# A change to a kernel

A Trainium2 kernel in raw Bass. Each change is traced through the code before it is run; then its result is given, and at the end why.

## The inputs

From the reference program:

~~~python
D_MODEL = 1024
BATCH = 1
SEQ = 512
DEPTH = 1
A_HEADS = 4
A_QK_DIM = 64
A_V_DIM = 128
A_WIDTH = A_HEADS * A_V_DIM
B_WIDTH = 512
B_CONV = 3
C_HEADDIM = 64
C_WIDTH = 512
C_HEADS = C_WIDTH // C_HEADDIM
C_GROUPS = 2
C_HPG = C_HEADS // C_GROUPS
C_STATE = 128
C_CONV = 4
C_CONV_CH = C_WIDTH + 2 * C_GROUPS * C_STATE
DT_MIN = 1e-3
DT_MAX = 1e-1
D_HEADS = 4
D_HEAD_DIM = 128
D_WIDTH = D_HEADS * D_HEAD_DIM
Q_BLOCK = 128
N_BRANCH = 4
BRANCH_WIDTH = 512
CHUNK = 64
D_FF = 2816
FFN_CONV = 3
EPS = 1e-6
NEG = -1e30
SPLITS = (A_HEADS * A_QK_DIM, A_HEADS * A_QK_DIM, A_WIDTH, A_WIDTH, A_HEADS, A_HEADS,
          B_WIDTH, B_WIDTH, B_WIDTH,
          C_WIDTH, C_CONV_CH, C_HEADS,
          D_WIDTH, D_WIDTH, D_WIDTH,
          N_BRANCH * D_MODEL)
P_IN = sum(SPLITS)
SPLIT_POINTS = tuple(int(v) for v in np.cumsum(SPLITS)[:-1])
kernel_name = 'hybrid_gated_mlstm_shortconv_ssd_stickbreak'
_drawn_inputs = setup_inputs
def setup_inputs(seed: int = 0) -> dict:
    key = jax.random.key(seed)
    ks = jax.random.split(key, 22)
    f32 = jnp.float32
    def nrm(k, shape, scale):
        return jax.random.normal(k, shape, f32) * scale
    def gain(k, shape):
        return 1.0 + 0.1 * jax.random.normal(k, shape, f32)
    dt0 = jnp.exp(jax.random.uniform(ks[9], (DEPTH, C_HEADS), f32, math.log(DT_MIN), math.log(DT_MAX)))
    return {
        'x': nrm(ks[0], (BATCH, SEQ, D_MODEL), 1.0),
        'mix_norm_g': gain(ks[1], (DEPTH, D_MODEL)),
        'w_in': nrm(ks[2], (DEPTH, D_MODEL, P_IN), D_MODEL ** -0.5),
        'a_igate_b': nrm(ks[3], (DEPTH, A_HEADS), 0.1),
        'a_fgate_b': jnp.linspace(3.0, 6.0, A_HEADS, dtype=f32)[None, :] + nrm(ks[4], (DEPTH, A_HEADS), 0.1),
        'a_norm_g': gain(ks[5], (DEPTH, A_WIDTH)),
        'b_conv_w': nrm(ks[6], (DEPTH, B_CONV, B_WIDTH), B_CONV ** -0.5),
        'c_conv_w': nrm(ks[7], (DEPTH, C_CONV, C_CONV_CH), C_CONV ** -0.5),
        'c_conv_b': nrm(ks[8], (DEPTH, C_CONV_CH), 0.02),
        'c_dt_bias': jnp.log(jnp.expm1(dt0)),
        'c_a_log': jnp.log(jax.random.uniform(ks[10], (DEPTH, C_HEADS), f32, 1.0, 16.0)),
        'c_d_skip': gain(ks[11], (DEPTH, C_HEADS)),
        'c_norm_g': gain(ks[12], (DEPTH, C_WIDTH)),
        'w_lift': nrm(ks[13], (DEPTH, N_BRANCH, BRANCH_WIDTH, D_MODEL), BRANCH_WIDTH ** -0.5),
        'w_out': nrm(ks[14], (DEPTH, D_MODEL, D_MODEL), D_MODEL ** -0.5),
        'ffn_norm_g': gain(ks[15], (DEPTH, D_MODEL)),
        'w_up': nrm(ks[16], (DEPTH, D_MODEL, 2 * D_FF), D_MODEL ** -0.5),
        'ffn_conv_w': nrm(ks[17], (DEPTH, FFN_CONV, 2 * D_FF), FFN_CONV ** -0.5),
        'ffn_conv_b': nrm(ks[18], (DEPTH, 2 * D_FF), 0.02),
        'w_down': nrm(ks[19], (DEPTH, D_FF, D_MODEL), D_FF ** -0.5),
        'final_norm_g': gain(ks[20], (D_MODEL,)),
    }
def setup_inputs(seed=0):
    import zlib
    import numpy as np
    out = dict(_drawn_inputs(seed))
    spreads = {}
    factors = {'a_igate_b': 8.0, 'c_conv_b': 5.022, 'ffn_conv_b': 4.88}
    for name, (base, spread) in spreads.items():
        noise = np.random.default_rng([zlib.crc32(name.encode()), seed]).standard_normal(out[name].shape)
        drawn = base * np.exp(spread * noise) if base else spread * noise
        out[name] = jnp.asarray(drawn.astype(out[name].dtype))
    for name, factor in factors.items():
        out[name] = (out[name] * factor).astype(out[name].dtype)
    return out
~~~

## The kernel

This version passes the check below. Parts that the changes do not touch are left out, as marked.

~~~python
from contextlib import ExitStack
import numpy as np
import concourse.bass as bass
from concourse import mybir
ALU = mybir.AluOpType
ACT = mybir.ActivationFunctionType
F32 = mybir.dt.float32
F32R = mybir.dt.float32r
P = 128
T = 512
D = 1024
KD = D // P
FF = 2816
NFF = FF // P
NB = T // P
BLK_W = [T - P * j for j in range(NB)]
BLK_O = [sum(BLK_W[:j]) for j in range(NB)]
PACK = sum(BLK_W)
# ... lines 19 to 24 left out
A_HEADS, C_HEADS, D_HEADS = 4, 8, 4
A_SCALE = 64 ** -0.5
D_SCALE = 128 ** -0.5
PRODUCTS = ("P1", "P5", "P6", "P3", "P7", "P2", "P4")
V_PRODUCTS = ("P1", "P2", "P5", "P3", "P6", "P7", "P4")
U_DQ, U_DK, U_V = 0, 4, 8
V_OF = {n: U_V + 2 * q for q, n in enumerate(V_PRODUCTS)}
U_SMALL = U_V + 2 * len(V_PRODUCTS)
SKIP = U_SMALL - U_V - 2
U_AQ, U_AK, U_AO, U_XBC = U_SMALL + 1, U_SMALL + 3, U_SMALL + 5, U_SMALL + 9
U_GL_D = U_XBC + 8
U_Z, U_B = U_GL_D + 12, U_GL_D + 16
# ... lines 37 to 47 left out
D_AT = [U_SMALL + 4 * h for h in range(D_HEADS)]
# ... lines 49 to 55 left out
V_BCW, V_CCW, V_CCB, V_CNG, V_DSK = 28, 40, 72, 80, 84
V_FCW = 88
N_VEC = V_FCW + 4 * 2 * NFF
def front_tiles():
    made = {}
    for u in range(U_OUT):
        n, who = 1, "dve"
        if U_V <= u < U_SMALL:
            n = 0
        elif U_AO <= u < U_AO + 4 or U_Z <= u < U_Z + 4:
# ... lines 66 to 71 left out
def build(nc, w_stream, w_quad, v_quad, xT, vecs, rowsm, finrow, out_tok):
    made = front_tiles()
    first_tile, order = {}, []
    counts = {"dve": 0, "act": 0}
    for u in range(U_OUT):
        first_tile[u] = len(order)
        n, who = made[u]
        for _ in range(n):
            counts[who] += 1
            order.append((who, counts[who]))
    PEEL = 4
    for u in range(U_OUT, U_UP + PEEL):
        first_tile[u] = len(order)
        counts["dve"] += 1
        order.append(("dve", counts["dve"]))
    TILES0, DVE0 = len(order), counts["dve"]
    BANK0 = 3 - first_tile[U_OUT]
    bank_of = [o % 8 if o < 8 else o % 3 if o < first_tile[U_OUT] else (o + BANK0) % 4 for o in range(TILES0)]
# ... lines 90 to 94 left out
    def at(name, shape, dt, offset):
        return nc.alloc_sbuf_tensor_at(name, shape, dt, offset=offset)
    class Map:
        def __init__(self, offset):
            self.at = offset
        def put(self, name, shape, dt=F32):
            size = 4 * int(np.prod(shape[1:]))
            t = at(name, shape, dt, self.at)
            self.at += (size + 31) // 32 * 32
            return t
# ... lines 105 to 117 left out
    vec = m.put("vec", [P, N_VEC])
    fcw = vec[:, V_FCW:N_VEC].rearrange("p (t c) -> p t c", c=4)
# ... lines 120 to 123 left out
    m.at = base + (m.at - base + LINE - 1) // LINE * LINE
    y_hi0 = m.put("y_hi0", [P, 4, T], F32R)
    y_lo0 = m.put("y_lo0", [P, 4, T], F32R)
    G0 = m.at
    merged = m.put("merged", [P, KD, T])
    gate = m.put("gate", [P, 2, T])
    m.at = G0 + 3 * 4 * 4 * T
    t0 = m.put("t0", [P, PACK])
    sp_lo = at("sp_lo", [P, PACK], F32R, m.at)
    t1 = m.put("t1", [P, PACK])
    A0 = m.at
# ... lines 135 to 137 left out
    C0 = m.at
    zy = m.put("zy", [P, 4, T])
    xbc = m.put("xbc", [P, 8, T])
    stg = m.put("stg", [P, 2, T])
    nmb = m.put("nmb", [P, T])
    enb = m.put("enb", [P, T])
    m.at += 4 * T
    Y1 = m.at
    y_hi1 = m.put("y_hi1", [P, 4, T], F32R)
    y_lo1 = m.put("y_lo1", [P, 4, T], F32R)
    assert m.at <= 229344, m.at
    y_hi, y_lo = (y_hi0, y_hi1), (y_lo0, y_lo1)
    g = Map(G0)
    dq, dk, dv = (g.put(n, [P, 4, T]) for n in ("dq", "dk", "dv"))
    sq1 = at("sq1", [P, KD, T], F32, base + 3 * RING * 4096)
    x_in = at("x_in", [P, KD, T], F32, C0 + 4 * 4 * T)
    s_hi = y_lo1[:, 3, :]
    s_lo = at("s_lo", [P, T], F32R, C0 + 13 * 4 * T)
    aq = at("aq", [P, A_HEADS // 2, T], F32, C0)
    sc_0 = at("sc_0", [P, 2 * T], F32, C0 + 2 * 4 * T)
    sc_1 = at("sc_1", [P, T], F32, C0 + 16 * 4 * T)
    assert C0 + 17 * 4 * T <= Y1
    g = Map(Y1)
    negm = g.put("negm", [P, T])
    g_sp = g.put("g_sp", [40, T])
    g_ab = g.put("g_ab", [40, T])
    g_x = g.put("g_x", [40, T])
    g_row = g.put("g_row", [P, T])
    g_nm = g.put("g_nm", [4, 2, T])
    g_i = g.put("g_i", [4, T])
    g = Map(C0 + 4 * 4 * T)
# ... lines 169 to 175 stand in the diff
    xdt = g.put("xdt", [P, NB, T])
    cbm = g.put("cbm", [P, PACK])
    abc = g.put("abc", [P, PACK])
    assert g.at <= C0
    g = Map(G0 - 8 * 4 * T)
    f_cv = g.put("f_cv", [P, 2, 2, T])
    f_si = g.put("f_si", [P, T])
    F0 = G0 - 8 * 4 * T
    p_hi = g.put("p_hi", [P, N_PLAIN, T], F32R)
    p_lo = g.put("p_lo", [P, N_PLAIN, T], F32R)
    TURNED = g.at
    def quarter(name, dt=F32):
        return g.put(name, [P, N_PAIR, 2 * P], dt)
    A11_AT = g.at
    a11_hi, a11_lo = quarter("a11_hi", F32R), quarter("a11_lo", F32R)
    a12_hi, a12_lo = quarter("a12_hi", F32R), quarter("a12_lo", F32R)
    A22_AT = g.at
    a22, a5, s2, s4 = (quarter(n) for n in ("a22", "a5", "s2", "s4"))
    assert g.at <= Y1 - 3 * 4 * T
    g.at = Y1 - 3 * 4 * T
# ... lines 196 to 200 left out
    s3 = at("s3", [P, N_PAIR, 2 * P], F32, S3_AT)
    QB = N_PAIR * 2 * P * 4
    def low(name, offset):
        return at(name, [P, N_PAIR, 2 * P], F32R, offset)
# ... lines 205 to 208 left out
    wr = at("wr", [P, RING, 1024], F32, Y1)
    wr2 = at("wr2", [P, RING, 1024], F32, F0 + 5 * 4 * T + QB)
    assert F0 + 5 * 4 * T + QB + 16384 <= A11_AT
    SPLIT = [(a5, h5, l5), (s2, h2, l2), (s4, h4, l4), (s3, h3, l3), (a22, h22, l22)]
    x1 = at("x1", [P, KD, T], F32, C0 + 5 * 4 * T)
    assert TURNED + KD * 4 * T <= C0 + 5 * 4 * T
    x2 = at("x2", [P, NB, D], F32, base + 3 * RING * 4096)
    fin_bc = at("fin_bc", [P, D], F32, F0 + 2 * 4 * T)
    x1_turned = at("x1_turned", [P, KD, T], F32, TURNED)
    wv = at("wv", [P, 2, 1024], F32, A0 + 6 * 4 * T)
    wv2 = at("wv2", [P, 2, 1024], F32, C0)
    def v_op(name, dt, offset):
        return at(name, [P, 4, 2 * P], dt, offset)
# ... lines 222 to 228 left out
    xg, st = at("xg", [P, NB, T], F32, base), f_ac
    GB = [ctx.enter_context(nc.psum_tensor(f"gb{i}", [P, T], F32)) for i in range(4)]
    X = [ctx.enter_context(nc.psum_tensor(f"xb{i}", [P, T], F32)) for i in range(4)]
    DOWN_PS = X + [GB[(TILES0 + BANK0 + q) % 4] for q in range(4)]
    Q11, Q12, Q21, Q22 = range(4)
    V_B, V_C, V_A = (X[1], X[2]), (X[3], X[0]), (GB[0], GB[1])
# ... lines 235 to 238 left out
    OPERAND = {"P1": (a11_hi, a11_lo, B_PS), "P5": (h5, l5, C_PS), "P6": (h2, l2, B_PS), "P3": (h4, l4, C_PS),
# ... lines 240 to 242 left out
    scr_a = nc.dram_tensor("scr_a", [8, PACK], F32).ap()
    names = """raw0 raw1 raw2 raw3 in0 in1 in2 in3 in4 in5 in6 in7 head0_0 head1_0 head0_1 head1_1 head0_2 head1_2 head_hi head_lo vec_loaded vec_rest rsm_loaded built filled masks masks_r
        hi_ready lo_ready unit_done psum_read_dve psum_read_act act_own dve_own
# ... lines 246 to 248 left out
        v_gained v_put d_scores d_masked d_soft_in d_soft d_sp_hi d_sp_lo d_suffix d_expo d_weights d_out d_hi d_lo
        g_sel g_sum g_split g_log g_rows g_en g_trans g_cols rows_out a_out
        a_nm a_en a_arg a_dec a_scores a_shared a_kept a_w a_wsum a_whi a_wlo a_sqhi a_sqlo a_numden a_h a_sq a_sum a_rstd a_y a_hi a_lo
        b_hi b_lo x_tap z_made
# ... lines 253 to 256 left out
    S = {n: ctx.enter_context(nc.semaphore(n)) for n in names}
# ... lines 258 to 262 left out
    def gain(v, k):
        return vec[:, v + k:v + k + 1]
# ... lines 265 to 282 left out
    def _(sp):
# ... lines 284 to 296 left out
        sp.dma_start(vec[:, V_BCW:], vecs[:, V_BCW:]).then_inc(S["vec_rest"], 16)
        def load(n):
            before = n - RING
            if before >= U_V + 2:
                before += SKIP
            elif before >= U_V:
                before += V_OF["P2"] - U_V
# ... lines 304 to 306 left out
        for n in range(RING, U_V):
# ... lines 308 to 310 left out
        for n in range(U_V, U_V + 2):
# ... lines 312 to 314 left out
        for n in range(U_V + 2, FROM):
# ... lines 316 to 346 left out
    def _(pool):
# ... lines 348 to 352 left out
        for k in range(KD):
            pool.tensor_tensor(x_in[:, k, :], x_in[:, k, :], stg[:, 1, :], ALU.mult).then_inc(S["n1_xn"], 1)
# ... lines 355 to 369 left out
        pool.wait_ge(S["unit_done"], U_V)
# ... lines 371 to 373 left out
        pool.affine_select(out=negm[:], in_=negm[:], compare_op=ALU.is_ge, fill=NEG, base=-1,
                           pattern=[[1, T]], channel_multiplier=-1).then_inc(S["masks"], 1)
        for j in range(2):
            v_add(wv, j, Q22, "P5", "wr_t")
        for j in range(2):
            v_add(wv2, j, Q12, "P3", "wr2_t")
        for j in range(2):
            v_add(wv, j, Q21, "P6", "wr_t")
        pool.wait_ge(S["unit_done"], U_SMALL)
        pool.memset(g_row[:], 0.0).then_inc(S["masks"], 1)
        pool.wait_ge(S["unit_done"], U_SMALL + 1)
        pool.memset(g_one[:], 1.0).then_inc(S["masks"], 1)
        pool.wait_ge(S["g_rows"], 1)
        pool.wait_ge(S["g_en"], 1)
        pool.dma_start(scr.rearrange("(w h) t -> h w t", h=4), g_nm[:, :, :]).then_inc(S["rows_out"], 16)
        pool.dma_start(scr_a, a_run[32:40, :]).then_inc(S["a_out"], 16)
        pool.wait_ge(S["rows_out"], 16)
        pool.wait_ge(S["a_out"], 16)
# ... lines 392 to 397 stand in the diff
            pool.dma_start(enb[:], scr[4 + h:5 + h, :].to_broadcast([P, T])).then_inc(S["a_en"], 16)
        for h in range(C_HEADS):
            if h:
                pool.wait_ge(S["c_arg"], 4 * h)
            else:
                pool.wait_ge(S["a_y"], 2 * A_HEADS)
            pool.dma_start(abc[:], scr_a[h:h + 1, :].to_broadcast([P, PACK])).then_inc(S["c_abc"], 16)
        pool.wait_ge(S["c_lo"], 4)
        pool.dma_start(x1[:], xT).then_inc(S["x_again"], 16)
        pool.wait_ge(S["x1_out"], 16 * NB)
        pool.wait_ge(S["unit_done"], U_DOWN)
        pool.dma_start(x2[:], scr_x.rearrange("(b q) f -> q b f", b=NB)).then_inc(S["x1_back"], 16)
        pool.wait_ge(S["f_lo"], NFF)
        pool.wait_ge(S["f_a22"], N_PAIR)
        pool.dma_start(fin_bc[:], finrow.to_broadcast([P, D])).then_inc(S["fin_loaded"], 16)
        def add(tile, j, q, name, sem):
            pool.wait_ge(S["lo_ready"], U_OF[name] + j + 1)
            pool.dma_start(tile[:, j, :], w_quad[q, j], accum_op=ALU.add).then_inc(S[f"{sem}{j}"], 16)
        for name, q in (("P1", Q12), ("P5", Q22), ("P6", Q21)):
# ... lines 417 to 421 left out
    def _(pe):
# ... lines 423 to 433 left out
        def bank_free(o):
            before = [p for p in range(o) if bank_of[p] == bank_of[o]]
            if before:
                who, n = order[before[-1]]
                pe.wait_ge(S[f"psum_read_{who}"], n)
        def unit(u):
            o = first_tile[u]
# ... lines 441 to 459 left out
            else:
                ins = gemm(gb(o)[:, :], u % RING, 0, xg if u < U_V else xn, range(KD))
            ins.then_inc(S["unit_done"], 1)
        def v_step(name, kk, tau, first, last_):
            w_at = V_OF[name] + kk // 2
            cols = slice(HALF * (kk % 2), HALF * (kk % 2) + HALF)
            t = slice(tau * P, tau * P + P)
            if name == "P1":
                hi_, lo_ = xn_hi[:, kk, t], xn_lo[:, kk, t]
            elif name == "P2":
                hi_, lo_ = xn_hi[:, 4 + kk, t], xn_lo[:, 4 + kk, t]
            elif name == "P4":
                t = slice(2 * P + tau * P, 3 * P + tau * P)
                hi_, lo_ = xn_hi[:, 4 + kk, t], xn_lo[:, 4 + kk, t]
            else:
                _, h, l = V_SPLIT[("P5", "P3", "P6", "P7").index(name)]
                hi_, lo_ = h[:, kk, t], l[:, kk, t]
            ps = {"P2": V_A, "P5": V_C, "P3": V_C}.get(name, V_B)[tau]
            for q, (x, w) in enumerate(((hi_, w_hi), (hi_, w_lo), (lo_, w_hi))):
                ins = pe.matmul(ps[:, :], x, w[:, w_at % RING, cols], start=(first and q == 0),
                                stop=(last_ and q == 2), skip_group_check=True)
# ... lines 481 to 487 stand in the diff
                if name in ("P1", "P2", "P3"):
                    if name == "P3":
                        pe.wait_ge(S["s_lo"], 2)
                    for j in range(2):
                        pe.wait_ge(S["lo_ready"], u + j + 1)
                        for tau in range(2):
                            if name == "P3" and j == 0:
                                pe.wait_ge(S["v_put"], 3 + tau)
                            for kk in (2 * j, 2 * j + 1):
# ... lines 497 to 502 stand in the diff
                    if name == "P6" and tau == 0:
                        pe.wait_ge(S["v_put"], 2)
                    elif name == "P7":
                        pe.wait_ge(S["s_read"], 3 + tau)
                    elif name == "P4":
                        pe.wait_ge(S["s_read"], 5 + tau)
                    for kk in range(4):
                        if kk == 2 and tau == 0:
                            pe.wait_ge(S["lo_ready"], u + 2)
                        ins = v_step(name, kk, tau, fresh and kk == 0, kk == 3)
                        if kk == 1 and tau == 1:
                            ins.then_inc(S["unit_done"], 1)
                    ins.then_inc(S["unit_done" if tau else "o_part"], 1)
        pe.wait_ge(S["built"], 1)
        for _ in range(10):
            pe.matmul(X[3][:, 0:P], ones[:], ones[:], start=True, stop=True)
        def head(u, k, w, x, first, last_):
            return pe.matmul(GB[u][:, :], w[:, u, k * P:k * P + P], xg(k)[x], start=first, stop=last_)
# ... lines 521 to 533 left out
        for u in range(U_OUT):
# ... lines 535 to 538 left out
            if u == U_V - 1:
                pe.wait_ge(S["n1_rstd"], 1)
            if U_V <= u < U_SMALL:
                if u == U_V:
# ... lines 543 to 546 left out
            if u == 3:
# ... lines 548 to 551 left out
                pe.matmul(X[0][:, :], ones[:], stg[:, 0, :], start=True, stop=True).then_inc(S["n1_sum"], 1)
                gemm(GB[u][:, :], u, 4 * P, xg, range(4, KD), first=False).then_inc(S["unit_done"], 1)
            if u == U_SMALL + 1:
                pe.wait_ge(S["g_sel"], 1)
                pe.wait_ge(S["psum_read_dve"], order[first_tile[U_SMALL]][1])
# ... lines 557 to 574 left out
            if u - 4 in D_AT:
# ... lines 576 to 578 left out
                else:
                    pe.wait_ge(S["g_split"], 1)
                    pe.wait_ge(S["psum_read_dve"], order[first_tile[U_SMALL] - 1][1])
# ... lines 582 to 588 left out
            if u - 3 in D_AT:
# ... lines 590 to 593 left out
                for j in range(NB):
                    for jj in range(j, NB):
                        for part in (sp_hi, sp_lo):
                            ins = pe.matmul(X[j][:, P * (jj - j):BLK_W[j]], (tri_r if jj == j else ones_r)[:],
                                            part[:, blk(jj)], start=(jj == j and part is sp_hi),
                                            stop=(jj == NB - 1 and part is sp_lo), skip_group_check=True)
                    ins.then_inc(S["d_suffix"], 1)
            if u in A_PAIR:
                g = A_PAIR.index(u)
                if g == 0:
                    pe.wait_ge(S["d_expo"], 4)
                    pe.wait_ge(S["d_lo"], 4)
                    pe.wait_ge(S["psum_read_dve"], order[first_tile[U_AO] - 1][1])
# ... lines 607 to 618 left out
            if u - 2 in A_AT:
                h = A_AT.index(u - 2)
                pe.wait_ge(S["a_w"], h + 1)
                if h % 2 == 0:
                    pe.wait_ge(S["a_kept"], NB * (h // 2 + 1))
                for j in range(NB):
                    pe.matmul(X[0][:, j * P:T], av[:, j, h * P:h * P + P], t0[:, blk(j)], start=(j == 0),
                              stop=(j == NB - 1), skip_group_check=True)
                pe.wait_ge(S["a_wlo"], h + 1)
                pe.matmul(X[1][:, :], ones_r[:], s_hi, start=True, stop=False)
                ins = pe.matmul(X[1][:, :], ones_r[:], s_lo[:], start=False, stop=True)
                ins.then_inc(S["a_numden"], 1)
            if u - 4 in A_AT:
                h = A_AT.index(u - 4)
                pe.wait_ge(S["a_sqlo"], h + 1)
                if h == 0:
                    pe.wait_ge(S["d_lo"], 4)
                else:
                    pe.wait_ge(S["a_rstd"], h)
# ... lines 638 to 644 stand in the diff
                        ins = pe.transpose(X[b][:, c * P:c * P + P], xbc[:, c, b * P:b * P + P], ident[:])
                    ins.then_inc(S["c_trans"], 1)
            if u in (C_T + 1, C_Y[1] + 1):
                g = 0 if u == C_T + 1 else 1
                if g == 0:
                    pe.wait_ge(S["c_xdt"], 4)
                else:
                    pe.wait_ge(S["c_z"], 2)
                for j in range(NB):
                    ins = pe.matmul(X[j][:, 0:BLK_W[j]], xbc[:, 4 + g, j * P:j * P + P], xbc[:, 6 + g, j * P:T],
                                    start=True, stop=True)
                    ins.then_inc(S["c_cb"], 1)
            if u in C_Y:
                p = C_Y.index(u)
                pe.wait_ge(S["c_w"], 2 * p + 2)
                if p >= 2:
                    pe.wait_ge(S["c_z"], p - 1)
                for j in range(NB):
                    for q, tt in enumerate((t0, t1)):
# ... lines 664 to 671 left out
        for u in range(U_OUT, U_UP):
            pe.wait_ge(S["lo_ready"], u + 1)
            bank_free(first_tile[u])
            for k in range(KD):
                if u == U_OUT:
                    pe.wait_ge(S["merged_ready"], k + 1)
                ins = gemm(gb(first_tile[u])[:, :], u % RING, k * P, mg, [k], first=(k == 0), last_=(k == KD - 1))
            ins.then_inc(S["unit_done"], 1)
        for u in range(U_UP, U_UP + PEEL):
            pe.wait_ge(S["lo_ready"], u + 1)
            bank_free(first_tile[u])
            for k in range(KD):
# ... lines 684 to 688 left out
                ins = gemm(gb(first_tile[u])[:, :], u % RING, k * P, x1g, [k], first=(k == 0), last_=(k == KD - 1))
            ins.then_inc(S["unit_done"], 1)
        with pe.Fori(0, UPS // 4) as i:
            for q in range(4):
                pe.wait_ge(S["lo_ready"], U_UP + PEEL + 4 * i + q + 1)
                pe.wait_ge(S["psum_read_dve"], DVE0 - 3 + 4 * i + q)
# ... lines 695 to 702 left out
        for k in range(N_PLAIN):
            pe.wait_ge(S["lo_ready"], U_DOWN + k + 1)
            pe.wait_ge(S["f_lo"], k + 1)
            for n in PLAIN_ORDER:
                if k == 0 and n >= 4:
                    pe.wait_ge(S["psum_read_dve"], DVE0 + UPS - 4 + (n - 4) + 1)
# ... lines 709 to 712 left out
        def step(name, j, half, tau, first, last_):
            hi_, lo_, ps = OPERAND[name]
            r, p = (U_OF[name] + j) % RING, 2 * j + half
            for q, (x, w) in enumerate(((hi_, w_hi), (hi_, w_lo), (lo_, w_hi))):
                ins = pe.matmul(ps[tau][:, :], x[:, p, tau * P:tau * P + P], w[:, r, fh(half)],
# ... lines 718 to 720 left out
        for name in PRODUCTS:
            if name == "P1":
                pe.wait_ge(S["o_half"], 2)
            elif name == "P5":
# ... lines 725 to 740 left out
            fresh = name in ("P1", "P5", "P2")
# ... lines 742 to 765 left out
    def _(act):
        own = [0]
        EXP_LN, SIGMOID, SILU = "natural_log_exp_and_others", "sigmoid_and_others", "silu_and_others"
        loaded = [None]
        def table(name):
            if loaded[0] != name:
                act.preload_act_table_set(name)
                loaded[0] = name
# ... lines 774 to 782 left out
        def rstd(out, summed, n):
            table(EXP_LN)
            link(act.activation(out, summed, ACT.Ln, bias=cst[:, 1:2], scale=1.0 / n))
            return act.activation(out, out, ACT.Exp, scale=-0.5)
        act.dma_start(vec[:, 0:V_BCW], vecs[:, 0:V_BCW]).then_inc(S["vec_loaded"], 16)
        table(EXP_LN)
# ... lines 789 to 797 left out
        for k in range(KD):
            act.wait_ge(S[f"in{k}"], 16)
            act.activation(y_hi[k // 4][:, k % 4, :], x_in[:, k, :], ACT.Identity, scale=gain(V_MIX, k))\
                .then_inc(S["xg_hi"], 1)
            if k == 0:
                head(1, 0)
            elif k in (2, 3):
                head(0, k - 1)
                head(1, k - 1)
        for k in range(KD):
            if k in (0, 4):
                hi(2 + k // 4, 2 + k // 4, 0)
            square(k)
        act.wait_ge(S["built"], 3)
        def evac(u):
            if made[u][0] == 0:
                return
            o = first_tile[u]
            ps = gb(o)
            if U_AO <= u < U_AO + 4:
                table(SIGMOID)
                act.activation(ao[:, u - U_AO, :], ps[:, :], ACT.Sigmoid).then_inc(S["psum_read_act"], 1)
            elif U_Z <= u < U_Z + 4:
                if u == U_Z:
# ... lines 822 to 827 stand in the diff
                if c == 0:
# ... lines 829 to 844 stand in the diff
                    if n == 0:
                        act.wait_ge(S["d_lo"], 4)
                    q = (u - g) % 3
                    table(SIGMOID)
                    if 1 <= n < 5:
                        act.wait_ge(S["psum_read_dve"], order[first_tile[U_GL_D + 3 * (n - 1) + 2] + q][1])
                    elif n >= 5:
                        act.wait_ge(S["merged_put"], 2 * (n - 5) + q + 1)
                    act.activation(gate[:, q, :], ps[:, :], ACT.Sigmoid).then_inc(S["psum_read_act"], 1)
        def v_hi_of(u):
            act.wait_ge(S["unit_done"], u - RING + 1)
            name = V_PRODUCTS[(u - U_V) // 2]
            j = (u - U_V) % 2
            if name == "P2":
                act.wait_ge(S[f"raw{j}"], 16 * (U_V // RING))
                src = raw[:, j, :]
            elif name in ("P3", "P7"):
                act.wait_ge(*((S[f"in{2 + j}"], 32) if name == "P3" else (S[f"wr2_t{j}"], 16)))
                src = wv2[:, j, :]
            else:
                n = ("P1", "P5", "P6", "P4").index(name)
# ... lines 866 to 871 left out
        def v_copy(out, ps, sem, n):
            act.wait_ge(S[sem], n)
            act.activation(out, ps[:, :], ACT.Copy).then_inc(S["v_put"], 1)
        def values(u):
# ... lines 876 to 890 left out
            elif u == V_OF["P5"]:
                v_copy(av[:, 3, :], V_C[1], "unit_done", V_OF["P5"] + 2)
# ... lines 893 to 903 left out
        for u in range(U_OUT):
            if U_V <= u < U_SMALL:
                values(u)
                continue
            if U_V - RING <= u < U_V:
# ... lines 909 to 914 left out
            if u == 2:
                act.wait_ge(S["n1_sum"], 1)
                rstd(stg[:, 1, :], X[0][:, :], D).then_inc(S["n1_rstd"], 1)
            if s - 4 in D_AT:
                h = D_AT.index(s - 4)
                table(EXP_LN)
# ... lines 921 to 923 left out
            if 2 <= u < 2 + KD // 2:
                for k in (2 * u - 4, 2 * u - 3):
                    act.wait_ge(S["n1_xn"], k + 1)
                    act.activation(xn_hi[:, k, :], x_in[:, k, :], ACT.Identity, scale=gain(V_MIX, k))\
                        .then_inc(S["n1_hi"], 1)
            if u == U_V - 1:
                act.wait_ge(S["xn_ready"], KD)
                for k in range(KD):
                    act.activation(x_in[:, k, :], x_in[:, k, :], ACT.Identity, scale=gain(V_MIX, k))\
# ... lines 933 to 937 left out
            if s - 1 in D_AT:
                h = D_AT.index(s - 1)
                table(EXP_LN)
# ... lines 941 to 945 left out
                act.activation(t1[:], t1[:], ACT.Ln, bias=cst[:, 0:1]).then_inc(S["d_soft_in"], 1)
            if s - 2 in D_AT:
                h = D_AT.index(s - 2)
                act.wait_ge(S["d_soft"], h + 1)
                act.activation(sp_hi[:], t1[:], ACT.Copy).then_inc(S["d_sp_hi"], 1)
            if s == U_SMALL + 3:
                table(EXP_LN)
# ... lines 953 to 955 left out
                act.activation(g_ab[:], g_ab[:], ACT.Ln, bias=cst[0:40, 0:1]).then_inc(S["g_log"], 1)
                act.activation(rsm[32:40, 3:4], rsm[32:40, 2:3], ACT.Exp).then_inc(S["g_log"], 1)
            if s == U_SMALL + 8:
                table(EXP_LN)
# ... lines 960 to 974 left out
            if s - 2 in A_AT:
# ... lines 976 to 979 left out
                act.activation(s_hi, stg[:, 0, :], ACT.Copy).then_inc(S["a_whi"], 1)
            if s in A_AT:
                h = A_AT.index(s)
                table(EXP_LN)
                act.wait_ge(S["a_arg"], 4 * (h + 1))
                act.activation(t0[:], t0[:], ACT.Exp).then_inc(S["a_dec"], 1)
            if s - 5 in A_AT:
                h = A_AT.index(s - 5)
                table(EXP_LN)
                act.wait_ge(S["a_sum"], h + 1)
                link(act.activation(t1[:, T:2 * T], GB[3][:, :], ACT.Ln,
                                    bias=cst[:, 1:2], scale=1.0 / P))
# ... lines 992 to 996 left out
            if U_B <= s - 1 < U_B + 12 and (s - 1 - U_B) % 3 == 2:
                c = (s - 1 - U_B) // 3
                act.wait_ge(S["psum_read_dve"], order[first_tile[U_B + 3 * c + 2]][1])
                if c == 0:
                    act.wait_ge(S["unit_done"], U_GL_D + 12)
                act.activation(y_hi[0][:, c, :], stg[:, 1, :], ACT.Copy).then_inc(S["b_hi"], 1)
            if s in C_AT:
                h = C_AT.index(s)
                table(EXP_LN)
# ... lines 1006 to 1026 left out
        for k in range(KD):
# ... lines 1028 to 1030 left out
            act.wait_ge(S["psum_read_dve"], order[first_tile[u]][1])
            act.activation(x1g(k)[0], x1[:, k, :], ACT.Identity, scale=gain(V_FFN, k)).then_inc(S["wo_hi"], 1)
# ... lines 1033 to 1039 left out
        for q in range(PEEL):
# ... lines 1041 to 1045 left out
            else:
                table(EXP_LN)
# ... lines 1048 to 1051 left out
                table(SILU)
            act.wait_ge(S["psum_read_dve"], order[first_tile[u]][1])
            act.activation(f_cv[:, half, side, :], f_sq[:], ACT.Identity, bias=fcw[:, q, 3:4],
                           scale=fcw[:, q, 2:3]).then_inc(S["f_tap"], 1)
            if side == 1:
                act.wait_ge(S["f_conv"], q)
                act.activation(f_si[:], f_cv[:, half, 0, :], ACT.Silu).then_inc(S["f_silu"], 1)
# ... lines 1059 to 1065 left out
        def up(i, q, p=None):
# ... lines 1067 to 1069 left out
            act.wait_ge(S["psum_read_dve"], DVE0 + 4 * i + q + 1)
            act.activation(f_cv[:, half, side, :], f_sq[:], ACT.Identity,
                           bias=fcw[:, tile, 3:4], scale=fcw[:, tile, 2:3]).then_inc(S["f_tap"], 1)
            if side == 1:
                act.wait_ge(S["f_conv"], tile)
                act.activation(f_si[:], f_cv[:, half, 0, :], ACT.Silu).then_inc(S["f_silu"], 1)
# ... lines 1076 to 1100 left out
        def hi_of(name, j):
# ... lines 1102 to 1110 left out
            else:
                n = ("P1", "P5", "P6", "P4").index(name)
# ... lines 1113 to 1115 left out
        def square_early(tt):
# ... lines 1117 to 1121 left out
            link(act.activation(st[:, 4 * tt + 2:4 * tt + 3], st[:, 4 * tt:4 * tt + 1], ACT.Identity,
                                bias=cst[:, 1:2], scale=1.0 / D))
        own_sq = [0]
        split_hi(0)
        for name in PRODUCTS:
# ... lines 1127 to 1130 left out
            elif name == "P3":
                split_hi(3)
                act.wait_ge(S["unit_done"], U_OF["P5"] + RING)
# ... lines 1134 to 1139 left out
            if name == "P2":
                square_early(0)
                square_early(1)
                table(EXP_LN)
# ... lines 1144 to 1148 left out
        for tt in range(NB - 1):
# ... lines 1150 to 1153 left out
            link(act.activation(st[:, 4 * tt + 3:4 * tt + 4], st[:, 4 * tt + 1:4 * tt + 2], ACT.Ln,
                                bias=st[:, 4 * tt + 2:4 * tt + 3], scale=1.0 / D))
            scale(tt)
            act.activation(x2[:, tt, fh(1)], xg[:, tt, :], ACT.Identity, scale=st[:, 4 * tt + 3:4 * tt + 4])\
                .then_inc(S["o_fin1"], 1)
        lc = 4 * (NB - 1)
        for n in range(2):
# ... lines 1161 to 1164 left out
            if n == 0:
                link(act.activation(st[:, lc + 5:lc + 6], st[:, lc + 1:lc + 2], ACT.Identity,
                                    bias=st[:, lc + 2:lc + 3], scale=1.0 / D))
            else:
                link(act.activation(st[:, lc + 3:lc + 4], st[:, lc + 4:lc + 5], ACT.Ln,
                                    bias=st[:, lc + 5:lc + 6], scale=1.0 / D))
        scale(NB - 1)
        for n in (2, 3):
            act.activation(x2[:, NB - 1, piece(n)], xg[:, NB - 1, 256 * (n - 2):256 * (n - 2) + 256], ACT.Identity,
# ... lines 1174 to 1178 left out
    def _(dve):
# ... lines 1180 to 1220 left out
        dve.tensor_tensor(stg[:, 0, :], sq1[:, 0, :], sq1[:, 1, :], ALU.add).then_inc(S["n1_acc"], 1)
        def evac(u):
# ... lines 1223 to 1225 left out
            o = first_tile[u]
            ps = gb(o)
            def read(ins):
                ins.then_inc(S["psum_read_dve"], 1)
            if u < U_DK:
                if u == 0:
                    dve.wait_ge(S["n1_rstd"], 1)
                read(dve.scalar_tensor_tensor(out=dq[:, u, :], in0=ps[:, :], scalar=D_SCALE, in1=stg[:, 1, :],
                                              op0=ALU.mult, op1=ALU.mult))
            elif u < U_V:
                read(dve.tensor_tensor(dk[:, u - U_DK, :], ps[:, :], stg[:, 1, :], ALU.mult))
            elif u == U_SMALL:
                read(dve.tensor_copy(g_in[:], ps[:, :]))
            elif U_AQ <= u < U_AK:
                read(dve.tensor_scalar(aq[:, u - U_AQ, :], ps[:, :], A_SCALE, None, ALU.mult))
            elif U_AK <= u < U_AO:
                read(dve.tensor_copy(ak[:, u - U_AK, :], ps[:, :]))
            elif U_XBC <= u < U_XBC + 8:
# ... lines 1244 to 1250 stand in the diff
                    ins = dve.scalar_tensor_tensor(out=w[:, back:T], in0=ps[:, 0:T - back],
                                                   scalar=vec[:, tap:tap + 1], in1=w[:, back:T],
                                                   op0=ALU.mult, op1=ALU.add)
                    if back < 3:
                        link(ins)
                read(ins)
            elif U_B <= u < U_B + 12:
                c, what = (u - U_B) // 3, (u - U_B) % 3
                if what == 0:
                    if c == 0:
                        dve.wait_ge(S["a_numden"], 4)
                    read(dve.tensor_copy(stg[:, 0, :], ps[:, :]))
                elif what == 1:
                    if c == 0:
                        dve.wait_ge(S["a_sum"], 4)
                    dve.wait_ge(S["psum_read_dve"], order[o - 1][1])
                    ins = dve.tensor_tensor(stg[:, 0, :], ps[:, :], stg[:, 0, :], ALU.mult)
                    read(ins)
                    dve.wait_ge(S["psum_read_dve"], order[o][1])
# ... lines 1270 to 1272 left out
                    link(dve.tensor_scalar(stg[:, 1, :], stg[:, 0, :], vec[:, tap + 2:tap + 3], None, ALU.mult))
                    for back in (1, 2):
                        link(dve.scalar_tensor_tensor(out=stg[:, 1, back:T], in0=stg[:, 0, 0:T - back],
                                                      scalar=vec[:, tap + 2 - back:tap + 3 - back],
                                                      in1=stg[:, 1, back:T], op0=ALU.mult, op1=ALU.add))
                else:
                    read(dve.tensor_tensor(stg[:, 1, :], ps[:, :], stg[:, 1, :], ALU.mult))
            for g in GL:
                if g <= u < g + 12 and (u - g) % 3 == 2:
                    b = list(GL).index(g)
                    t = (u - g) // 3
                    for q in range(2):
                        k = 2 * t + q
                        dve.wait_ge(S["psum_read_act"], order[o - 2 + q][1])
                        gt = gate[:, q, :]
                        ps = gb(o + q)
                        if b == 0:
                            dve.tensor_tensor(merged[:, k, :], ps[:, :], gt, ALU.mult)\
                                .then_inc(S["psum_read_dve"], 1)
                        else:
                            dve.tensor_tensor(gt, ps[:, :], gt, ALU.mult).then_inc(S["psum_read_dve"], 1)
                            dve.wait_ge(S["psum_read_dve"], order[o + q][1])
# ... lines 1295 to 1298 left out
        def v_lo_of(u):
            name = V_PRODUCTS[(u - U_V) // 2]
            j = (u - U_V) % 2
# ... lines 1302 to 1357 left out
        for u in range(U_OUT):
            if U_V <= u < U_SMALL:
                if u == U_V:
                    values()
                continue
            if U_V - RING <= u < U_V:
# ... lines 1364 to 1369 left out
            if s - 4 in D_AT:
                h = D_AT.index(s - 4)
                for j in range(NB):
                    dve.wait_ge(S["d_suffix"], NB * h + j + 1)
# ... lines 1374 to 1390 left out
            if s - 2 in D_AT:
# ... lines 1392 to 1396 left out
                split_lo(sp_lo[:], t1[:], sp_hi[:]).then_inc(S["d_sp_lo"], 1)
# ... lines 1398 to 1401 left out
            if s == U_SMALL + 2:
# ... lines 1403 to 1405 left out
                ps = GB[3]
                link(dve.tensor_scalar(g_i[:], ps[0:4, :], rsm[0:4, 0:1], None, ALU.add))
                link(dve.tensor_scalar(g_x[0:4, :], ps[32:36, :], rsm[0:4, 1:2], -1.0, ALU.add, ALU.mult))
                dve.tensor_scalar(g_x[32:40, :], ps[64:72, :], rsm[32:40, 1:2], None, ALU.add)\
# ... lines 1410 to 1429 left out
                    if j < NB - 1:
                        link(ins)
                ins.then_inc(S["g_rows"], 1)
            if s == U_SMALL + 11:
                dve.wait_ge(S["g_trans"], 1)
                dve.tensor_copy(colT[:, :, :], GB[3][:, :].rearrange("p (b c) -> p b c", b=NB))\
                    .then_inc(S["g_cols"], 1)
                dve.wait_ge(S["g_cols"], 1)
            if s in A_AT:
                h = A_AT.index(s)
                dve.wait_ge(S["a_nm"], 16 * (h + 1))
                if h:
                    dve.wait_ge(S["a_numden"], h)
                else:
                    dve.wait_ge(S["d_weights"], 4)
                for j in range(NB):
                    dve.tensor_scalar(t0[:, blk(j)], nmb[:, j * P:T], colT[:, j, h:h + 1], 0.0, ALU.add,
                                      ALU.min).then_inc(S["a_arg"], 1)
# ... lines 1448 to 1455 stand in the diff
                    dve.tensor_tensor(t0[:, 0:BLK_O[2]], t0[:, 0:BLK_O[2]], sc_0[:, 0:BLK_O[2]], ALU.mult)
                    ins = dve.tensor_tensor(t0[:, BLK_O[2]:PACK], t0[:, BLK_O[2]:PACK],
                                            sc_1[:, 0:PACK - BLK_O[2]], ALU.mult)
                else:
                    for j in range(NB):
                        ins = dve.tensor_tensor(t0[:, blk(j)], t0[:, blk(j)], even_scores(j), ALU.mult)
                link(ins)
                for j in range(NB):
                    ins = dve.tensor_tensor(t0[:, diag(j)], t0[:, diag(j)], causal[:], ALU.mult)
                ins.then_inc(S["a_w"], 1)
                dve.wait_ge(S["a_w"], h + 1)
                link(dve.tensor_copy(stg[:, 0, 0:P], t0[:, 0:P]))
                link(dve.tensor_tensor(stg[:, 0, P:T], t0[:, P:T], t0[:, blk(1)], ALU.add))
                link(dve.tensor_tensor(stg[:, 0, 2 * P:T], stg[:, 0, 2 * P:T], t0[:, blk(2)], ALU.add))
                dve.tensor_tensor(stg[:, 0, 3 * P:T], stg[:, 0, 3 * P:T], t0[:, blk(3)], ALU.add)\
                    .then_inc(S["a_wsum"], 1)
            if s - 2 in A_AT:
                h = A_AT.index(s - 2)
                dve.wait_ge(S["a_whi"], h + 1)
                split_lo(s_lo[:], stg[:, 0, :], s_hi).then_inc(S["a_wlo"], 1)
# ... lines 1476 to 1492 left out
            if s - 5 in A_AT:
                h = A_AT.index(s - 5)
                dve.wait_ge(S["a_rstd"], h + 1)
                dve.wait_ge(S["psum_read_act"], order[first_tile[U_AO + 3]][1])
                dve.scalar_tensor_tensor(out=t1[:, 0:T], in0=t1[:, 0:T], scalar=vec[:, V_AG + h:V_AG + h + 1],
# ... lines 1498 to 1504 left out
            if U_B <= s - 1 < U_B + 12 and (s - 1 - U_B) % 3 == 2:
                c = (s - 1 - U_B) // 3
                dve.wait_ge(S["b_hi"], c + 1)
                split_lo(y_lo[0][:, c, :], stg[:, 1, :], y_hi[0][:, c, :]).then_inc(S["b_lo"], 1)
# ... lines 1509 to 1524 left out
                        own[0] += 1
            if s in C_AT:
                h = C_AT.index(s)
                tt = (t0, t1)[h % 2]
                dve.wait_ge(S["c_abc"], 16 * (h + 1))
                if h >= 2:
                    dve.wait_ge(S["c_y"], h // 2)
                for j in range(NB):
                    dve.tensor_scalar(tt[:, blk(j)], abc[:, blk(j)], colT[:, j, 64 + h:65 + h], 0.0,
                                      ALU.subtract, ALU.min).then_inc(S["c_arg"], 1)
            if s - 1 in C_AT:
                h = C_AT.index(s - 1)
                tt = (t0, t1)[h % 2]
                dve.wait_ge(S["c_dec"], h + 1)
                dve.wait_ge(S["dve_own"], own[0])
                dve.wait_ge(S["c_cbm"], NB * (h // 4 + 1))
                dve.tensor_tensor(tt[:], tt[:], cbm[:], ALU.mult).then_inc(S["c_w"], 1)
            if s - 1 in C_Y:
                p = C_Y.index(s - 1)
# ... lines 1544 to 1550 stand in the diff
                dve.wait_ge(S["c_z"], p + 1)
                dve.tensor_tensor(zy[:, p, :], zy[:, p, :], xs, ALU.mult).then_inc(S["c_fin"], 1)
            if s == C_SQ + 1:
                dve.wait_ge(S["c_sq"], 4)
                link(dve.tensor_tensor(t0[:, 0:T], t0[:, 0:T], t0[:, T:2 * T], ALU.add))
                link(dve.tensor_tensor(t0[:, 0:T], t0[:, 0:T], t1[:, 0:T], ALU.add))
                dve.tensor_tensor(t0[:, 0:T], t0[:, 0:T], t1[:, T:2 * T], ALU.add).then_inc(S["c_acc"], 1)
            if s == C_SQ + 4:
                dve.wait_ge(S["c_rstd"], 1)
                dve.wait_ge(S["c_fin"], 4)
                for c in range(4):
                    dve.scalar_tensor_tensor(out=zy[:, c, :], in0=zy[:, c, :],
                                             scalar=vec[:, V_CNG + c:V_CNG + c + 1], in1=t1[:, 0:T],
                                             op0=ALU.mult, op1=ALU.mult).then_inc(S["c_fin"], 1)
            if s == C_SQ + 5:
                for c in range(4):
                    dve.wait_ge(S["c_hi"], c + 1)
                    split_lo(y_lo[1][:, c, :], zy[:, c, :], y_hi[1][:, c, :]).then_inc(S["c_lo"], 1)
            for k in merged_at(s):
# ... lines 1570 to 1575 left out
        for k in range(KD):
            u = U_OUT + k
            dve.wait_ge(S["unit_done"], u + 1)
            dve.tensor_tensor(x1[:, k, :], gb(first_tile[u])[:, :], x1[:, k, :], ALU.add)\
                .then_inc(S["psum_read_dve"], 1)
            dve.wait_ge(S["psum_read_dve"], order[first_tile[u]][1])
# ... lines 1582 to 1588 left out
        for q in range(PEEL):
# ... lines 1590 to 1596 left out
            dve.tensor_tensor(f_sq[:], gb(first_tile[u])[:, :], f_rs[:], ALU.mult).then_inc(S["psum_read_dve"], 1)
            dve.wait_ge(S["psum_read_dve"], order[first_tile[u]][1])
# ... lines 1599 to 1611 left out
        def up(i, q, p=None):
            side, half = q % 2, q // 2
            tile, pair = PEEL + 4 * i + q, PEEL // 2 + 2 * i + half
            w, ps = f_cv[:, half, side, :], GB[(TILES0 + BANK0 + q) % 4]
            dve.wait_ge(S["unit_done"], U_UP + PEEL + 4 * i + q + 1)
            dve.wait_ge(S["f_conv"], tile)
            dve.tensor_tensor(f_sq[:], ps[:, :], f_rs[:], ALU.mult).then_inc(S["psum_read_dve"], 1)
# ... lines 1619 to 1671 left out
        def take(n, tt, h, sign, sem):
            ps = DOWN_PS[n]
            dve.tensor_tensor(x2[:, tt, fh(h)], x2[:, tt, fh(h)], ps[:, :], sign).then_inc(S[sem], 1)
# ... lines 1675 to 1700 left out
        for j in range(RING - 1):
            lo_of("P5", j)
        product_read("P1", B0, (0, 1), 0, ALU.add, "s_read", (S["o_half"], 2 * NB))
        lo_of("P5", 3)
# ... lines 1705 to 1707 left out
        product_read("P5", C0_, (2, 3), 1, ALU.subtract, "s_read", (S["s_read"], 8))
# ... lines 1709 to 1754 left out
def lay_out(inputs):
# ... lines 1756 to 1763 left out
    def put(u, w, width=P):
        for n in range(w.shape[1] // width):
            stream[u + n] = slabs(w[:, n * width:(n + 1) * width])
# ... lines 1767 to 1777 left out
    put(U_Z, cz); put(U_XBC, cx)
# ... lines 1779 to 1795 left out
    stream = np.concatenate([stream[:U_V], values[2], stream[U_SMALL:]])
# ... lines 1797 to 1805 left out
    vec = np.zeros((P, N_VEC), np.float32)
    vec[:, V_MIX:V_MIX + 8] = cols(f["mix_norm_g"])[:, :, 0]
    vec[:, V_FFN:V_FFN + 8] = cols(f["ffn_norm_g"])[:, :, 0]
    vec[:, V_FIN:V_FIN + 8] = cols(f["final_norm_g"])[:, :, 0]
    vec[:, V_AG:V_AG + 4] = cols(f["a_norm_g"])[:, :, 0]
    vec[:, V_BCW:V_BCW + 12] = cols(f["b_conv_w"][0]).reshape(P, 12)
    vec[:, V_CCW:V_CCW + 32] = cols(f["c_conv_w"][0]).reshape(P, 32)
    vec[:, V_CCB:V_CCB + 8] = cols(f["c_conv_b"])[:, :, 0]
    vec[:, V_CNG:V_CNG + 4] = cols(f["c_norm_g"])[:, :, 0]
    vec[:, V_DSK:V_DSK + 4] = cols(np.repeat(f["c_d_skip"], 64, axis=1))[:, :, 0]
# ... lines 1816 to 1818 left out
    vec[:, V_FCW:] = fc.reshape(P, -1)
# ... lines 1820 to 1826 left out
    return {"w_stream": stream, "w_quad": quad, "v_quad": values, "xT": xT, "vecs": vec, "rowsm": rows, "finrow": fin}
# ... lines 1828 to 1839 left out
~~~

## The check

Each version is built for the chip and then run in the instruction-level simulator with its race detector on. The run must end, and the outputs must be finite and agree with the reference within bounds. A version can fail by a data race, a semaphore race, a deadlock, NaN or inf, wrong values, a read of memory that it has not written, or a refusal by the build. The simulator fills memory that was never written with NaN and refuses most reads of bytes that still belong to an earlier tile.

## Change 1, to the kernel above

~~~diff
--- before.py
+++ after.py
@@ -169,7 +169,7 @@
     a_run = g.put("a_run", [40, PACK])
     g_one = g.put("g_one", [40, T])
     g_b = g.put("g_b", [40, T])
-    sp_hi = g.put("sp_hi", [P, PACK], F32R)
+    sp_hi = at("sp_hi", [P, PACK], F32R, C0 + 14 * 4 * T)
     g_in = g.put("g_in", [P, T])
     assert g.at <= C0 + 12 * 4 * T
     g = Map(A0)
@@ -392,6 +392,8 @@
         for h in range(A_HEADS):
             if h:
                 pool.wait_ge(S["a_arg"], 4 * h)
+            else:
+                pool.wait_ge(S["d_suffix"], NB * D_HEADS)
             pool.dma_start(nmb[:], scr[h:h + 1, :].to_broadcast([P, T])).then_inc(S["a_nm"], 16)
             if h:
                 pool.wait_ge(S["a_h"], h)
@@ -481,7 +483,7 @@
             return ins
         def values():
             pe.wait_ge(S["xn_ready"], KD)
-            pe.wait_ge(S["psum_read_dve"], order[first_tile[U_V - 1]][1])
+            pe.wait_ge(S["psum_read_dve"], order[first_tile[U_V - 3]][1])
             for name in V_PRODUCTS:
                 u = V_OF[name]
                 fresh = name in ("P1", "P2", "P5")
@@ -497,6 +499,8 @@
                                 ins = v_step(name, kk, tau, fresh and kk == 0, kk == 3)
                         ins.then_inc(S["unit_done"], 1)
                     continue
+                if name == "P5":
+                    pe.wait_ge(S["psum_read_dve"], order[first_tile[U_V - 1]][1])
                 pe.wait_ge(S["s_lo"], {"P5": 1, "P6": 3, "P7": 4, "P4": 4}[name])
                 pe.wait_ge(S["lo_ready"], u + 1)
                 for tau in range(2):
@@ -638,7 +642,7 @@
                 pe.matmul(GB[3][:, :], ones_r[:], s_hi, start=True, stop=False)
                 pe.matmul(GB[3][:, :], ones_r[:], s_lo[:], start=False, stop=True).then_inc(S["a_sum"], 1)
             if u == C_T:
-                pe.wait_ge(S["z_made"], 8)
+                pe.wait_ge(S["z_made"], 4)
                 pe.wait_ge(S["a_h"], 4)
                 for b in range(NB):
                     for c in range(4):
@@ -822,6 +826,10 @@
                     act.wait_ge(S["a_scores"], 2)
                     act.wait_ge(S["a_w"], A_HEADS)
                 table(SILU)
+                if u == U_Z:
+                    act.wait_ge(S["psum_read_dve"], order[first_tile[U_XBC + 7]][1])
+                b = 2 * (u - U_Z)
+                act.activation(xbc[:, b:b + 2, :], xbc[:, b:b + 2, :], ACT.Silu).then_inc(S["z_made"], 1)
                 act.activation(zy[:, u - U_Z, :], ps[:, :], ACT.Silu).then_inc(S["psum_read_act"], 1)
             elif U_XBC <= u < U_XBC + 8:
                 c = u - U_XBC
@@ -829,16 +837,8 @@
                     act.wait_ge(S["vec_rest"], 16)
                     act.wait_ge(S["a_out"], 16)
                     act.wait_ge(S["psum_read_dve"], order[first_tile[U_V] - 1][1])
-                if c >= 2:
-                    act.wait_ge(S["z_made"], c - 1)
-                table(SILU)
-                act.activation(stg[:, c % 2, :], ps[:, :], ACT.Identity, bias=vec[:, V_CCB + c:V_CCB + c + 1],
+                act.activation(xbc[:, c, :], ps[:, :], ACT.Identity, bias=vec[:, V_CCB + c:V_CCB + c + 1],
                                scale=vec[:, V_CCW + 4 * c + 3:V_CCW + 4 * c + 4]).then_inc(S["x_tap"], 1)
-                for b in (c - 1, c) if c == 7 else (c - 1,) if c else ():
-                    if b == 4:
-                        act.wait_ge(S["d_suffix"], NB * D_HEADS)
-                    act.wait_ge(S["psum_read_dve"], order[first_tile[U_XBC + b]][1])
-                    act.activation(xbc[:, b, :], stg[:, b % 2, :], ACT.Silu).then_inc(S["z_made"], 1)
             for g in GL:
                 if g <= u < g + 12 and (u - g) % 3 < 2:
                     n = list(GL).index(g) * 4 + (u - g) // 3
@@ -1244,7 +1244,7 @@
                 c = u - U_XBC
                 if c == 0:
                     dve.wait_ge(S["vec_rest"], 16)
-                w = stg[:, c % 2, :]
+                w = xbc[:, c, :]
                 dve.wait_ge(S["x_tap"], c + 1)
                 for back in (1, 2, 3):
                     tap = V_CCW + 4 * c + 3 - back
@@ -1448,8 +1448,6 @@
             if s - 1 in A_AT:
                 h = A_AT.index(s - 1)
                 dve.wait_ge(S["a_dec"], h + 1)
-                if h == 0:
-                    dve.wait_ge(S["z_made"], 8)
                 dve.wait_ge(S["a_scores"], h // 2 + 1)
                 dve.wait_ge(S["a_kept"], NB * (h // 2 + 1))
                 if h % 2:
@@ -1544,7 +1542,7 @@
                 dve.wait_ge(S["c_y"], p + 1)
                 xs = xbc[:, p, :]
                 if p == 0:
-                    dve.wait_ge(S["z_made"], 8)
+                    dve.wait_ge(S["z_made"], 4)
                     dve.wait_ge(S["psum_read_act"], order[first_tile[U_Z + 3]][1])
                 dve.scalar_tensor_tensor(out=xs, in0=xs, scalar=vec[:, V_DSK + p:V_DSK + p + 1],
                                          in1=X[p % 2][:, :], op0=ALU.mult, op1=ALU.add).then_inc(S["c_z"], 1)
~~~

### Trace

1. Hunks in order.
- `sp_hi` moves to `C0 + 14 * 4 * T`; `g_in` slides down in the `C0 + 4 * 4 * T` map.
- Pool's first `nmb` DMA gains a wait for `d_suffix` 16.
- PE `values()` waits for the read of unit U_V-3 instead of U_V-1; P5 gets the U_V-1 wait.
- PE at `C_T`: `z_made` 8 becomes 4.
- ACT: four two-slice Silu ops move into the `U_Z` evacuations, in place on `xbc`.
- ACT at `U_XBC`: Identity writes `xbc[:, c, :]` rather than `stg`; the Silu loop, its `z_made` waits and its `d_suffix` wait go.
- DVE taps work on `xbc[:, c, :]`.
- DVE loses `z_made` 8 at the first A head.
- DVE `C_Y`: `z_made` 8 becomes 4.

2. Addresses, in units of 4*T = 2048 bytes from C0. `zy` is 0-4, `xbc` 4-12, `stg` 12-14, `nmb` 14-15, `enb` 15-16, then `m.at += 4 * T` gives 16-17, where `sc_1` sits. PACK = 512+384+256+128 = 1280, or 5120 bytes = 2.5 units. New `sp_hi` is 14-16.5, inside 17 = Y1. It overlaps `nmb`, `enb` and half of `sc_1`. `a_run` is 4-6.5, `g_one` 6.5-7.5, `g_b` 7.5-8.5, `g_in` now 8.5-9.5 (was 11-12). The map assertion only loosens. No space grows.

3. Can `nmb` or `enb` land on `sp_hi` while PE still reads it? The suffix loop increments `d_suffix` once per j, so 4 per head and 16 after head 3. Each increment rides the last matmul of that j, and matmuls complete in program order. Pool waits 16 before `pool.dma_start(nmb[:]...)`; the `enb` DMA follows on the same sequencer, so it is issued after that wait. Closed by `pool.wait_ge(S["d_suffix"], NB * D_HEADS)`.

4. Can `sc_1` land on it? Its writer is not printed, but A scores start from `A_PAIR`, where PE first waits `d_expo` 4 and `d_lo` 4. Head 3's output follows head 3's suffix sums. Ordered for any writer consuming those scores.

5. What held 14-16.5 before `sp_hi`? `nmb`, `enb` and `sc_1` come later. The V operand offsets are left out (lines 222-228). If any lies there, its PE reads precede head 0's scores in PE order, and the ACT write waits `d_soft`, which descends from those scores. ACT and DVE work on V operands also comes before the head in their FIFO programs.

6. Does the new pool wait make a cycle? DVE at `A_AT[0]` waits `a_nm` 16, hence `d_suffix` 16. That needs `sp_hi` and `sp_lo` of head 3, made at s = U_SMALL+14. Right after, DVE waits `d_weights` 4, itself downstream of head 3's suffix (`d_expo` is at s-4), and the kernel before the change completes that wait. So the suffix never depended on what follows this point. Pool has no work in between that the D heads need: its masks and `a_out` are already issued. No cycle.

7. ACT writes `xbc[c]` one unit earlier than before. What was there? c=0 waits `a_out` 16 first, so `a_run` has been read out. Pool starts that DMA after `g_rows` and `g_en`; `g_rows` ends DVE's gate arithmetic that would use `g_one` and `g_b`. `g_in` covers half of `xbc[4]` and half of `xbc[5]`; it is copied at U_SMALL and selected by PE into GB[3] at U_SMALL+1, the sums DVE uses for `g_i` and `g_x`, all ahead of `g_rows`. The transposes feed `colT`, whose apparent source `g_row` lies at Y1. Lines 1410-1429 are left out, but the dataflow reaches `a_out`. Old `sp_hi` was the only reason for `if b == 4`, and it has left.

8. `g_in` now covers `x_in` slices 4 and 5 rather than 7. The earlier layout already overlaid the slices from 0 upward with `a_run` in the same phase. DVE writes `g_in` after `values()`, and `x_in` is consumed into `xn` before `values()` (`xn_ready` KD).

9. Taps for c=0, 3, 7. ACT writes `xbc[c]` and increments `x_tap`; DVE waits `x_tap` c+1, then does back = 1, 2, 3 with `link` after the first two, and `read(ins)` on the third. Each slice is separate, so the old double-buffer wait is unnecessary. At `U_Z`, ACT waits the DVE count of U_XBC+7, covering all eight in the FIFO queue. Units U_Z+0..3 give b = 0, 2, 4, 6: every slice once, `z_made` reaching 4. Two adjacent slices make 1024 contiguous fp32, legal for ScalarE in SBUF. `table(SILU)` precedes them. The removed table load leaves Identity; the Trainium skill's ScalarE page puts cheap fillers such as identity and copy in every set.

10. Is `stg` still safe with DVE's `z_made` 8 gone? That wait kept `stg[:, 0, 0:P]` writes from overtaking Silu reads of `stg`. Nothing in the XBC path touches `stg` now. Earlier `stg[:, 1]` readers are pool and the dq/dk evacuations, all before `values()`. Closed.

11. Could `z_made` 4 at `C_T` deadlock? PE needs ACT's evacuation of U_Z+3, hence unit U_Z+3 must be issued before that wait. `C_T` is in left-out lines. Printed hints: `C_T` also waits `a_h` 4, late in the A heads, while ACT at U_Z already waits `a_w` 4. So `C_T` lies near or past U_Z, but its exact number is not shown. No printed line shows a cycle. Both printed consumers use 4, matching the total.

12. `values()`: P1 writes V_B = X[1], X[2]; P2 writes GB[0], GB[1]; P5 writes V_C = X[3], X[0]. Eight units occupy banks 0..7. If banks 4..7 were X[0], X[1], X[2], X[3], unit 6 would be X[2], P1's second tile, and a wait for unit 5 would leave it open. Is that the map? `n1_sum` uses X[0] at u == 3, and ACT reads it for `n1_rstd`. PE waits `n1_rstd` only at `u == U_V - 1`, i.e. unit 7. Unit 4 in X[0] would overwrite that sum with no such wait. So X[0] belongs to unit 7.

13. This corrects the suspicion in step 12: the consistent map is units 4, 5, 6, 7 in X[1], X[2], X[3], X[0]. The definition of `gb` is left out. Then U_V-3 = 5 covers X[1] and X[2], GB[0] and GB[1] are units 0 and 1, and P5's new U_V-1 wait covers X[3] and X[0] before their first write. P3 reuses V_C after P5; P6, P7 and P4 reuse V_B. Closed by `pe.wait_ge(S["psum_read_dve"], order[first_tile[U_V - 1]][1])` before P5.

14. Weighing: no printed access lacks an order. The riskiest new access is P1's write of X[2], closed by the U_V-3 wait under the bank map that the `n1_rstd` wait implies. Next is the place of `C_T` relative to U_Z, unseen. The sp_hi overlay is closed by `d_suffix` 16. The forecast is a pass, with a bank race or a hang as residual risks.

Verdict before the run: it passes the check (chance of passing: 81 in 100).

### Result

The version passed the check. It also gave the right result on a Trainium2 chip.

## Why change 1 passed

A near version deadlocked:

~~~text
DeadlockException: Deadlock detected!
simulate(): machine quiescent with 42 timeline(s) still parked — deadlock:
  core 0 I-2307: parked on SemWait { wait: SyncWait { sync_type: semaphore, id: 130, ant_name: Some("psum_read_dve"), wait_mode: sem_ge_imm, wait_value: Some(40), wait_reg: None }, receive_overhead_ns: 29 }
  core 0 I-2324: parked on D
~~~

From that version to this one:

~~~diff
--- before.py
+++ after.py
@@ -1543,5 +1543,5 @@
                 xs = xbc[:, p, :]
                 if p == 0:
-                    dve.wait_ge(S["z_made"], 8)
+                    dve.wait_ge(S["z_made"], 4)
                     dve.wait_ge(S["psum_read_act"], order[first_tile[U_Z + 3]][1])
                 dve.scalar_tensor_tensor(out=xs, in0=xs, scalar=vec[:, V_DSK + p:V_DSK + p + 1],
~~~

The change cuts the increments of `z_made` from eight to four, so every wait on it for more than 4 must shrink or go too. Each of the four `U_Z` evacuations runs one Silu over `xbc[:, b:b + 2, :]`, with b = 0, 2, 4, 6, and adds 1. All eight slices are then covered and the count ends at 4.

The easiest place to break is the DVE wait at `p == 0`, which now reads `dve.wait_ge(S["z_made"], 4)`. The near version differs only there and asks for 8, a value that no printed increment can reach. By the code, DVE would stop there, so `c_z` never rises, and PE's `pe.wait_ge(S["c_z"], 2)` and all later DVE reads of PSUM stay undone. The parked wait on `psum_read_dve` at 40 is likely one that needs such a read. The message names no engine for I-2307, and its second entry is cut off.

The rule comes from the code: a `wait_ge` can be met only if the increments that can arrive reach its value. The other two old waits for 8 are handled as well: PE at `C_T` asks for 4, and the DVE wait in the first A head is gone, together with the `stg` reads it protected.

The trace in hindsight. The forecast was right. Steps 9 and 11 decided it: "`z_made` reaching 4", and both printed consumers ask for 4.

Step 8 is false in "`x_in` is consumed into `xn` before `values()` (`xn_ready` KD)". At `u == U_V - 1` ACT waits `xn_ready` KD and only then reads and rewrites all eight `x_in` slices, so `x_in` is still in use after that point; its later reader is not printed. Step 7 opens too broadly: `xbc[c]` is written one unit earlier only for c = 0 to 6, since the old loop already wrote slice 7 in the evacuation of its own unit.

Step 5 rested on left-out V offsets, steps 7 and 11 partly on left-out lines, and steps 12 and 13 on an inferred map for the left-out `gb`. The pass settles for the run that step 11's feared cycle at `C_T` does not occur, and it is consistent with the bank map without printing it.

To carry over. When a change merges several semaphore increments into fewer, recount the final value and check every wait on that semaphore, on every engine, against it.
